# A change to a kernel

A Trainium2 kernel in raw Bass. Each change is traced through the code before it is run; then its result is given, and at the end why.

## The inputs

From the reference program:

~~~python
D_MODEL = 1024
BATCH = 1
SEQ = 1024
DEPTH = 1
DEC_BATCH = 8
DEC_SEQ = 1
PAST_LEN = 2048
PAGE_SIZE = 128
HEAD_DIM = 64
NSA_HEADS = 8
NSA_GROUPS = 2
HPG = NSA_HEADS // NSA_GROUPS
ROT_DIM = HEAD_DIM // 4
ROPE_THETA = 500000.0
CMP_BLK = 32
CMP_STRIDE = 16
CMP_HID = HEAD_DIM
SLC_BLK = 64
N_SEL = 16
WINDOW = 512
Q_BLK = 128
HG_HEADS = 4
HG_FDIM = 128
HG_IDIM = 128
HG_CHUNK = 64
D_FF = 2816
CONV_W = 3
EPS = 1e-6
NEG = -1e30
NSA_WIDTH = NSA_HEADS * HEAD_DIM
KV_WIDTH = NSA_GROUPS * HEAD_DIM
HG_FWIDTH = HG_HEADS * HG_FDIM
HG_IWIDTH = HG_HEADS * HG_IDIM
IN_SPLITS = (NSA_WIDTH, KV_WIDTH, KV_WIDTH, KV_WIDTH, KV_WIDTH, KV_WIDTH, KV_WIDTH, 3 * NSA_HEADS,
             HG_FWIDTH, HG_FWIDTH, HG_IWIDTH, HG_IWIDTH, D_MODEL, D_MODEL)
N_IN = sum(IN_SPLITS)
kernel_name = 'nsa_hgrn2_gated_hybrid_step'
~~~

The reference program's inputs, by name, type and shape:

~~~text
x_prompt: float32 [1, 1024, 1024]
x_sample: float32 [8, 1, 1024]
cache_cmp_k: float32 [1, 160, 128, 2, 64]
cache_cmp_v: float32 [1, 160, 128, 2, 64]
cache_slc_k: float32 [1, 160, 128, 2, 64]
cache_slc_v: float32 [1, 160, 128, 2, 64]
cache_win_k: float32 [1, 8, 512, 2, 64]
cache_win_v: float32 [1, 8, 512, 2, 64]
state_hgrn: float32 [1, 8, 4, 128, 128]
state_ffn_conv: float32 [1, 8, 2, 2816]
page_table: int32 [8, 16]
c_prompt: float32 [1, 1024]
c_sample: float32 [8, 1024]
ada_w: float32 [1, 1024, 6144]
ada_b: float32 [1, 6144]
norm_attn: float32 [1, 1024]
norm_ffn: float32 [1, 1024]
w_in: float32 [1, 1024, 5400]
q_gain: float32 [1, 64]
k_gain: float32 [1, 3, 64]
cmp_w1: float32 [1, 2, 2048, 64]
cmp_w2: float32 [1, 2, 64, 64]
cmp_pe: float32 [1, 2, 32, 64]
hg_lb: float32 [2, 512]
hg_norm: float32 [1, 128]
w_br_nsa: float32 [1, 512, 1024]
w_br_hg: float32 [1, 512, 1024]
w_out: float32 [1, 1024, 1024]
w_up: float32 [1, 1024, 5632]
conv_w: float32 [1, 3, 2816]
conv_b: float32 [1, 2816]
w_down: float32 [1, 2816, 1024]
~~~

## The kernel

This version passes the check below. Parts that the changes do not touch are left out, as marked.

~~~python
import math
import numpy as np
import concourse.bass as bass
import concourse.mybir as mybir
F32 = mybir.dt.float32
F32R = mybir.dt.float32r
BF16 = mybir.dt.bfloat16
I32 = mybir.dt.int32
U32 = mybir.dt.uint32
U8 = mybir.dt.uint8
ALU = mybir.AluOpType
ACT = mybir.ActivationFunctionType
AX = mybir.AxisListType
P = 128
D = 1024
KT = D // P
SEQ = 1024
NB = 8
TOK = SEQ + NB
TT = SEQ // P
CH = TOK // 3
HD = 64
NH = 8
NG = 2
HPG = NH // NG
CMP_STRIDE = 16
NSUB_P = SEQ // CMP_STRIDE
NC_P = NSUB_P - 1
# ... lines 29 to 36 left out
NS_S = PAST // SLC + 1
WIN = 512
HGH = 4
DFF = 2816
FT = DFF // P
EPS = 1e-6
X3 = 4128
# ... lines 44 to 48 left out
class Core:
    pass
class Unit:
    def __init__(self, kind, t, h, lo, n, last):
        self.kind, self.t, self.h, self.lo, self.n, self.last = kind, t, h, lo, n, last
# ... lines 54 to 57 left out
        self.sem, self.base, self.n, self.per = sem, 0, 0, None
    def link(self, eng, ins):
        self.n += 1
        ins.then_inc(self.sem, 1)
        eng.wait_ge(self.sem, self.base + self.n)
    def enter(self, i, per):
        self.before = self.base + self.n
# ... lines 65 to 71 left out
    add = np.zeros((P, 2, P), np.float32)
# ... lines 73 to 106 left out
def allocate(nc):
# ... lines 108 to 122 left out
    s.ring, s.ring_short = region("ring", 8192)
    s.work, s.work_short = region("work", 25904)
    s.ident = sb("ident", [P, P], F32)
    s.identb = sb("identb", [P, P], BF16)
    s.ones = sb("ones", [P, P], F32)
    s.add = sb("add", [P, 2, P], BF16)
# ... lines 129 to 138 left out
    s.psall = nc.alloc_psum_tensor("psall", [P, 8 * 512], F32)
    s.ps = [s.psall[:, 512 * i:512 * (i + 1)] for i in range(8)]
    s.stage_sems = []
    def sem(name):
        s.stage_sems.append(nc.alloc_semaphore(name))
        return s.stage_sems[-1]
    s.sem = sem
# ... lines 146 to 148 left out
    s.oN = view(s.work, 0, 4, TOK)
    s.oH = view(s.work, 4128, 4, TOK)
    s.qT = view(s.work, 8256, 4, TOK)
    s.ksT = view(s.work, 12384, TOK)
    s.kwT = view(s.work, 13416, TOK)
    s.vkv = view(s.work, 14448, TT + 1, 2, P)
    s.vhi = view(s.work, 16752, TT + 1, 512)
    s.gates = view(s.work, 21360, TT + 1, 24)
    s.kcT = view(s.work, 21576, NB + 1, P)
    s.vc = view(s.work, 22728, NB + 1, P)
    return s
def wait(eng, sem, value):
    if not isinstance(value, int) or value > 0:
        eng.wait_ge(sem, value)
def recycle(nc, s):
    nc.clear_and_free_semaphores(s.stage_sems)
    nc.all_engine_barrier()
    s.stage_sems.clear()
def view(t, start, *shape):
    n = 1
    for x in shape:
        n *= x
# ... lines 171 to 177 stand in the diff
def high(eng, hi, src):
    return eng.tensor_copy(hi, src)
def low(eng, lo, src, hi):
    return eng.tensor_tensor(lo, src, hi, ALU.subtract)
def product(pe, out, w, x, first, last):
    pe.matmul(out, w[0], x[0], start=first, stop=False)
    pe.matmul(out, w[0], x[1], start=False, stop=False)
    return pe.matmul(out, w[1], x[0], start=False, stop=last)
class Norm:
    def __init__(self, s, name, A, shift, t, lo, sq, logs, rstd, part, banks):
        self.s, self.A, self.shift, self.t, self.lo = s, A, shift, t, lo
        self.sq, self.logs, self.rstd, self.part, self.banks = sq, logs, rstd, part, banks
        self.squared, self.summed, self.rstd_ready = (s.sem(f"{name}_{x}") for x in ("squared", "summed", "rstd"))
        self.scaled, self.hi_ready, self.ready = (s.sem(f"{name}_{x}") for x in ("scaled", "hi", "ready"))
    def square(self, act, k):
        wait(act, self.summed, k - 1)
        act.activation(self.sq[k % 2], self.s.xT[:, k, :], ACT.Square).then_inc(self.squared, 1)
    def sum(self, pe, k):
        pe.wait_ge(self.squared, k + 1)
        for c in range(3):
            last = pe.matmul(self.s.ps[self.banks[c]][:, 0:CH], self.s.ones[:, :], self.sq[k % 2][:, c * CH:(c + 1) * CH],
                             start=(k == 0), stop=(k == KT - 1))
        last.then_inc(self.summed, 1)
    def root(self, act):
        s = self.s
        act.wait_ge(self.summed, KT)
        for c in range(3):
            last = act.activation(self.logs[:, c * CH:(c + 1) * CH], s.ps[self.banks[c]][:, 0:CH], ACT.Ln,
                                  bias=s.eps[:, 0:1], scale=1.0 / D)
        s.act_chain.link(act, last)
        act.activation(self.rstd, self.logs, ACT.Exp, scale=-0.5).then_inc(self.rstd_ready, 1)
        act.wait_ge(self.rstd_ready, 1)
    def take_high(self, act):
        s = self.s
        for k in range(KT):
            act.wait_ge(self.scaled, k + 1)
            act.activation(s.hT[:, k, 0:SEQ], self.t[:, k, 0:SEQ], ACT.Identity,
                           bias=s.mod[:, self.shift + k, 0:1]).then_inc(self.hi_ready, 1)
    def scale_and_take_low(self, v):
        s, ch, t = self.s, self.s.dve_chain, self.t
        dec = slice(SEQ, TOK)
        part = self.part
        ch.link(v, v.tensor_tensor(part, s.xT[:, :, dec], self.A[:, :, 1:NB + 1], ALU.mult))
# ... lines 221 to 224 left out
        def take_low(k):
            v.wait_ge(self.hi_ready, k + 1)
            v.scalar_tensor_tensor(out=self.lo[:, k, 0:SEQ], in0=t[:, k, 0:SEQ], scalar=s.mod[:, self.shift + k, 0:1],
                                   in1=s.hT[:, k, 0:SEQ], op0=ALU.add, op1=ALU.subtract).then_inc(self.ready, 1)
# ... lines 229 to 234 left out
def stage_modulation(nc, s, T, norm, projections):
    x_tm = view(s.work, 0, TT + 1, D)
    rows = view(s.work, 9216, P)
# ... lines 238 to 250 left out
    with nc.Block() as block:
        @block.sync
        def _(sp):
            sp.dma_start(s.ident[:, :], T["c_ident"]).then_inc(c_in, 16)
            sp.dma_start(c_tm[0:1, :], T["c_prompt"]).then_inc(c_in, 16)
            sp.dma_start(c_tm[1:NB + 1, :], T["c_sample"]).then_inc(c_in, 16)
            for n in range(PANELS):
                wait(sp, panel_used, n - 3)
# ... lines 259 to 267 left out
        def _(act):
            act.dma_start(rows[0:48, :], T["ada_b"][0].rearrange("(r p) -> r p", p=P)).then_inc(x_in, 16)
            act.dma_start(rows[48:56, :], T["norm_attn"][0].rearrange("(r p) -> r p", p=P)).then_inc(x_in, 16)
            act.dma_start(rows[56:64, :], T["norm_ffn"][0].rearrange("(r p) -> r p", p=P)).then_inc(x_in, 16)
            act.dma_start(rows[64:72, :], T["hg_lb"].rearrange("a (r p) -> (a r) p", p=P)).then_inc(x_in, 16)
            act.dma_start(rows[72:73, :], T["hg_norm"]).then_inc(x_in, 16)
# ... lines 274 to 282 left out
            for g in range(1, NGRP, 2):
                t, half = g // 2, g % 2
# ... lines 285 to 295 left out
        def _(pe):
# ... lines 297 to 314 left out
            for g in range(NGRP):
                t, half = g // 2, g % 2
# ... lines 317 to 338 left out
        def _(v):
# ... lines 340 to 353 left out
            for g in range(0, NGRP, 2):
                t, half = g // 2, g % 2
# ... lines 356 to 368 left out
    ch = s.dve_chain
# ... lines 370 to 375 left out
        self.raw = [view(home[g % 2], 4096, KT, w) for g, (_, w) in enumerate(self.groups)]
        self.hi, self.lo = ([short[g % 2](at, KT, w) for g, (_, w) in enumerate(self.groups)] for at in (0, 4096))
# ... lines 378 to 389 left out
def stage_token_major(nc, s, T, weights, norm):
    groups, raw, w_hi, w_lo, w_loaded = weights.groups, weights.raw, weights.hi, weights.lo, weights.loaded
# ... lines 392 to 403 left out
    normed, turned, turn_read = s.sem("t_normed"), s.sem("t_turned"), s.sem("t_turn_read")
# ... lines 405 to 407 left out
    with nc.Block() as block:
# ... lines 409 to 448 left out
            def turn(u):
                g, t = u // NT, u % NT
                if u < 0 or g > 2:
                    return
                n = rows_of(t)
                pe.wait_ge(normed, u + 1)
                if u >= 2:
                    pe.wait_ge(turn_read, u - 1)
                out = s.ps[6 + u % 2]
                if g == 0:
                    for j in range(HPG):
                        last = pe.transpose(out[:, j * P:j * P + n], qn[u % 3][0:n, j * P:(j + 1) * P],
                                            s.ident[0:n, 0:n])
                else:
                    at = 256 if g == 1 else 0
                    last = pe.transpose(out[:, 0:n], qn[u % 3][0:n, at:at + P], s.ident[0:n, 0:n])
                last.then_inc(turned, 1)
# ... lines 466 to 543 left out
        def _(v):
# ... lines 545 to 551 left out
            for u in range(3 * NT):
# ... lines 553 to 558 left out
                if g == 0:
                    kinds, heads, gain, out = NG, HPG, 0, qn[u % 3]
                elif g == 1:
                    kinds, heads, gain, out = 2, NG, 1, qn[u % 3]
                else:
                    kinds, heads, gain, out = 1, NG, 3, qn[u % 3]
# ... lines 565 to 572 left out
                shape = (n, kinds, heads, HD)
# ... lines 574 to 601 left out
def stage_compress(nc, s, T):
    rows = [view(s.ring, 2048 * a, CMP_STRIDE, P) for a in range(2)]
    pairs = [view(s.ring, 4096 + 2048 * a, NG, 8, P) for a in range(2)]
# ... lines 605 to 618 left out
    turned, mixed, made = s.sem("c_turned"), s.sem("c_mixed"), s.sem("c_made")
# ... lines 620 to 644 left out
    with nc.Block() as block:
        @block.sync
        def _(sp):
# ... lines 648 to 657 left out
            for a, src in enumerate((T["p_ck"], T["p_cv"])):
                sp.dma_start(rows[a][0:NSUB_P].rearrange("p t c -> p (t c)"),
                             src[0, 0].rearrange("(n t) g d -> n (t g d)", t=CMP_STRIDE)).then_inc(prompt_in[a], 16)
        @block.gpsimd
        def _(pool):
            pool.wait_ge(idx_ready, 1)
            for b in range(NB):
                for a, src in enumerate((T["cache_cmp_k"], T["cache_cmp_v"])):
                    pool.wait_ge(turned, 4 * (2 * b + a) + 4)
# ... lines 667 to 671 left out
        def _(pe):
            pe.wait_ge(small, 160)
            pe.transpose(s.ps[6][:, 0:32], pe_rows[0:32, :], s.ident[0:32, 0:32]).then_inc(pe_terms, 1)
# ... lines 675 to 682 left out
            def turn(q, a, n):
                pe.wait_ge(*((prompt_in[a], 16) if isinstance(q, int) and q == 0 else (rows_in[a], 16 * q)))
                for bank in range(4):
                    wait(pe, evac_a if bank % 2 else evac_v, 2 * (2 * q + a - 1) + bank // 2 + 1)
                    for j in range(4):
                        last = pe.transpose(s.ps[bank][:, j * P:j * P + n], rows[a][0:n, 4 * bank + j, :],
                                            s.ident[0:n, 0:n])
                    last.then_inc(turned, 1)
            def mix(q, a, n):
                pe.wait_ge(evac_a, 2 * (2 * q + a) + 2)
                pe.wait_ge(evac_v, 2 * (2 * q + a) + 2)
                wait(pe, summed, 2 * q + a - 1)
# ... lines 695 to 698 left out
            def make(q, a, n):
                m = n - 1
                pe.wait_ge(gelu, 2 * q + a + 1)
                wait(pe, placed, 2 * q + a - 1)
# ... lines 703 to 711 left out
        def evacuate(eng, copy, done, banks):
            def run(q, a, n):
                wait(eng, mixed, 2 * q + a - 1)
                for bank in banks:
                    eng.wait_ge(turned, 4 * (2 * q + a) + bank + 1)
                    src = view(s.ps[bank], 0, 2, 2, P)
# ... lines 718 to 724 left out
        def _(act):
            act.wait_ge(pe_terms, 1)
            def lift_gelu(q, a, n):
                m = n - 1
                act.wait_ge(mixed, 2 * q + a + 1)
                wait(act, summed, 2 * q + a - 1)
                src = view(s.ps[4 + a], 0, NG, P)
                act.activation(lifted[a][0:HD, :, 0:m], src[HD:P, :, 1:n], ACT.Identity,
                               bias=pe_h[0:HD, a:a + 1]).then_inc(lift, 1)
                act.wait_ge(summed, 2 * q + a + 1)
                wait(act, made, 2 * q + a - 1)
                act.activation(act_h[a][0:HD, :, 0:m], hid[a][0:HD, :, 0:m], ACT.Gelu_apprx_tanh).then_inc(gelu, 1)
            act.wait_ge(pe_read, 2)
            pipeline(act, evacuate(act, lambda o, i: act.activation(o, i, ACT.Copy), evac_a, (1, 3)), lift_gelu, nothing)
        @block.vector
        def _(v):
# ... lines 741 to 746 left out
            v.tensor_copy(view(s.work, X3 + 256, 32), s.ps[6][:, 0:32]).then_inc(pe_read, 1)
            v.wait_ge(pe_terms, 2)
            v.tensor_copy(pe_h[0:HD, :], s.ps[7][0:HD, 0:2]).then_inc(pe_read, 1)
            def add(q, a, n):
                m = n - 1
                v.wait_ge(lift, 2 * q + a + 1)
                wait(v, gelu, 2 * q + a - 1)
                src = view(s.ps[4 + a], 0, NG, P)
                v.tensor_tensor(hid[a][0:HD, :, 0:m], src[0:HD, :, 0:m], lifted[a][0:HD, :, 0:m],
                                ALU.add).then_inc(summed, 1)
            def place(q, a, n):
                m = n - 1
                v.wait_ge(made, 2 * q + a + 1)
                if a == 0:
                    keys = s.kcT.rearrange("p q n -> p (q n)")
                    for g in range(NG):
                        half = slice(g * HD, (g + 1) * HD)
                        last = v.tensor_copy(keys[half, bass.ds(q * P, m)], s.ps[6][half, g * P:g * P + m])
                else:
                    values = s.vc.rearrange("p q n -> p (q n)")
                    last = v.tensor_copy(values[0:m, bass.ds(q * P, P)], s.ps[7][0:m, 0:P])
# ... lines 768 to 822 stand in the diff
            sp.dma_start(cmp_add_f, T["c_cmp_add"]).then_inc(masks_in, 16)
# ... lines 824 to 999 stand in the diff
    buf = [view(s.ring, 2048 * i, 16, P) for i in range(BUFS)]
    of = [(b + 2) % BUFS for b in range(NB)]
    win_keys = [view(s.ring, 512 * b, 4, P) for b in range(NB)]
    win_vals = [view(s.ring, 4096 + 512 * b, 4, P) for b in range(NB)]
    keysT = [view(s.work, 8256 + 2048 * i, 16, P) for i in range(2)]
    win_keysT = [view(s.work, 8256 + 512 * b, 4, P) for b in range(NB)]
    scT = view(s.work, 12384, 16, ROWS)
    prT = view(s.work, 13408, 16, ROWS)
    win_scT, win_prT = view(s.work, 15544, 4, ROWS), view(s.work, 15800, 4, ROWS)
    rows = view(s.work, X3, 2048)[0:ROWS]
    Y = X3 + 2048
    qbd = view(s.work, Y, ROWS)
    knew = view(s.work, Y + 64, 2, NB)
    gate = view(s.work, Y + 80, 3)[0:ROWS]
    own = view(s.work, Y + 88, NB)[0:ROWS]
    over = view(s.work, Y + 96, NS_S)
# ... lines 1016 to 1020 left out
    grp = view(s.work, Y + 448, NB * NG)
# ... lines 1022 to 1031 left out
    turned, evac_v, evac_a = s.sem("d_turned"), s.sem("d_evac_v"), s.sem("d_evac_a")
# ... lines 1033 to 1036 left out
    o_rows = view(s.work, X3, NB, P)[0:NH]
    O = s.psall[0:NH, 6 * 512:8 * 512].rearrange("p (b c) -> p b c", c=P)
    with nc.Block() as block:
        @block.sync
        def _(sp):
            for b in range(NB):
                sp.dma_start(win_keys[b], T["cache_win_k"][0, b].rearrange("(p t) g d -> p t (g d)", t=4)).then_inc(wk_in, 16)
            sp.dma_start(gate, T["gate_rows"].rearrange("b (h c) -> (b h) c", c=3)).then_inc(small, 16)
# ... lines 1045 to 1051 left out
        def _(pool):
            def gather(src, b):
                pool.indirect_dma_start(
                    out=buf[of[b]].rearrange("p t c -> p (t c)"), out_offset=None,
                    in_=src[0].rearrange("n (j t) g d -> (n j) (t g d)", t=CMP_STRIDE),
                    in_offset=bass.IndirectOffsetOnAxis(ap=s.gidx[:, b:b + 1], axis=0)).then_inc(buf_in[of[b]], 16)
            for b in range(NB):
                if b >= 2:
                    pool.wait_ge(turned, 4 * (b - 1))
                gather(T["cache_slc_k"], b)
            for b in range(NB):
                if b < BUFS:
                    pool.wait_ge(turned, NB + 4 * (b + BUFS + 1))
# ... lines 1065 to 1068 left out
        def _(pe):
# ... lines 1070 to 1076 left out
            def turn_keys(src, chunks, first):
                for c in range(chunks):
                    for k in range(4):
                        last = pe.transpose(s.ps[(first + c) % 4][:, k * P:(k + 1) * P], src[:, 4 * c + k, :], s.ident[:, :])
                    last.then_inc(turned, 1)
# ... lines 1082 to 1120 left out
            steps = (compressed_rows, compressed_weights, importance, window_rows, window_weights)
# ... lines 1122 to 1155 left out
            head = lambda w, b: w[:, b * NH:(b + 1) * NH]
# ... lines 1157 to 1187 left out
        def _(act):
            ch = s.act_chain
            exps = [0]
# ... lines 1191 to 1197 left out
            copy = lambda o, i: act.activation(o, i, ACT.Copy)
# ... lines 1199 to 1324 left out
    raw = [view(s.ring, 2048 * i + 1024, KT, P) for i in range(2)]
# ... lines 1326 to 1331 left out
    X = [view(s.work, 21360 + 1024 * i, SEQ) for i in range(2)]
    AT = view(s.work, 23408, TT, P)
    kdT = view(s.work, 24432, TT, P)
    o_tm = view(s.work, 21360 + 1024, TT, P)
    masks = view(s.work, 25456, 256).bitcast(U8).rearrange("p (l n) -> p l n", l=8)
    st = view(s.work, 25712, 192)
    lb, om, e2, most = (st[:, 4 * i:4 * i + 4] for i in (0, 1, 2, 4))
    dec, dec_d, ssq, rstd, lnv = (st[:, 24 + 8 * i:32 + 8 * i] for i in range(5))
    od, sqd, lnd, rstd_d, part = (st[:, 64 + 8 * i:72 + 8 * i] for i in range(5))
# ... lines 1341 to 1345 left out
    diff, exped, x_ready = s.sem("g_diff"), s.sem("g_exped"), s.sem("g_x_ready")
# ... lines 1347 to 1637 left out
        self.raw = [view(t, at + 2048, 2, KT, P) for t, at in ((s.ring, 0), (s.work, 16512))]
        self.hi, self.lo = ([short(at + o, 2, KT, P) for short, at in ((s.ring_short, 0), (s.work_short, 16512))]
                            for o in (0, 2048))
# ... lines 1641 to 1643 left out
        for branch, c in enumerate((C_GA, C_GB)):
# ... lines 1645 to 1649 left out
    raw, w_hi, w_lo, loaded = gate_weights.raw, gate_weights.hi, gate_weights.lo, gate_weights.loaded
# ... lines 1651 to 1653 left out
    part = view(s.work, 23696, TOK)
# ... lines 1655 to 1769 left out
    raw = [view(s.ring, 2048 * i + 1024, KT, P) for i in range(2)]
    w_hi, w_lo = ([s.ring_short(2048 * i + at, KT, P) for i in range(2)] for at in (0, 1024))
    part = view(s.ring, 4096, NB)
# ... lines 1773 to 1859 left out
        self.raw = [view(s.ring, 4096 * f + 2048, 2, KT, P) for f in range(2)]
        self.split = [[s.ring_short(4096 * f + 2048 * i, 2, KT, P) for i in range(2)] for f in range(2)]
        self.rows = view(s.work, 19208, DFF)
# ... lines 1863 to 1866 left out
        for part in range(2):
# ... lines 1868 to 1875 left out
    hi, lo = s.hT, s.work_short(0, KT, TOK)
# ... lines 1877 to 1883 left out
    rows = up_weights.rows
# ... lines 1885 to 1892 left out
    buf_out, turned, copied, out = s.sem("f_buf_out"), s.sem("f_turned"), s.sem("f_copied"), s.sem("f_out")
# ... lines 1894 to 1896 left out
    def groups(eng, body, per=None, ch=None):
# ... lines 1898 to 2127 left out
    turned, done = s.sem("o_turned"), [s.sem("o_done_v"), s.sem("o_done_a")]
# ... lines 2129 to 2203 left out
    for name, shape in _OUTS:
# ... lines 2205 to 2215 left out
~~~

## The check

Each version is built for the chip and then run in the instruction-level simulator with its race detector on. The run must end, and the outputs must be finite and agree with the reference within bounds. A version can fail by a data race, a semaphore race, a deadlock, NaN or inf, wrong values, a read of memory that it has not written, or a refusal by the build. The simulator fills memory that was never written with NaN and refuses most reads of bytes that still belong to an earlier tile. The race detector takes semaphore waits and drains, with what follows from them, as order. Queue order serves between TensorE's matmuls and transposes, except in the row-tile case below; on another engine it does not order a compute instruction's write after an earlier compute instruction's read, whatever the distance. It also counts as data races, when nothing orders them, two engines on one PSUM bank and 32-partition quadrant, reads included; two matmuls from different row tiles of one tiling mode into one bank and quadrant; and two Pool instructions in which different Q7 cores both read or both write the same 16 partitions, the cores being counted from each operand's start partition. A wait on an engine's compute instruction covers its earlier compute instructions. Most reads of SBUF or PSUM bytes last written under another tensor's name are refused, padding included.

## Change 1, to the kernel above

~~~diff
--- before.py
+++ after.py
@@ -171,7 +171,7 @@
     v = t[:, start:start + n]
     if len(shape) == 1:
         return v
-    names = "abcd"[:len(shape)]
+    names = "abcdef"[:len(shape)]
     return v.rearrange(f"p ({' '.join(names)}) -> p {' '.join(names)}", **dict(zip(names, shape)))
 def bc(ap, shape):
     return ap.to_broadcast(list(shape))
@@ -768,55 +768,88 @@
                 last.then_inc(placed, 1)
             pipeline(v, evacuate(v, v.tensor_copy, evac_v, (0, 2)), add, place)
 def stage_prompt_attention(nc, s, T):
-    prob = [view(s.ring, 1024 * i, 1024) for i in range(2)]
-    probT = [view(s.ring, 2048 + 1024 * i, 1024) for i in range(2)]
-    o_tm = [view(s.ring, 4096 + 512 * i, 512) for i in range(2)]
-    part = view(s.ring, 5120, 512)
-    top = view(s.ring, 5632, 2, 8)
-    total = view(s.ring, 5648, 4, 8)
-    coef = view(s.ring, 5680, 8)
+    PROB = 6656
+    prob = view(s.ring, 0, PROB)
+    cmp_prob = view(s.ring, PROB, NH, HD)
+    kx = [s.ring_short(PROB + 512, SEQ), s.work_short(24136, SEQ)]
+    ka = [s.work_short(12384, SEQ), s.work_short(13416, SEQ)]
+    k_raw = [s.ksT, s.kwT]
+    split_T = [[s.work_short(1024 * i + 512 * part, 512) for part in range(2)] for i in range(3)]
+    cmp_mul = view(s.work, 3072, TT, HD)
+    o_low = view(s.work, 3584, 512)
+    HALF = TT // 2
+    values = [s.work_short(at, HALF, 2, NG, 2, HD) for at in (X3, 14448)]
+    v_late = view(s.work, 0, HALF, 2, P)
+    q_split = [[s.work_short(6176 + 1024 * i + 512 * part, HPG, P) for part in range(2)] for i in range(2)]
     cmp_add = view(s.work, 23880, 256).bitcast(BF16).rearrange("p (t n) -> p t n", t=TT)
-    cmp_add_f = view(s.ring, 6144, TT, HD)
-    cmp_mul = view(s.ring, 6656, TT, HD)
+    cmp_add_f = view(s.ring, 0, TT, HD)
+    vc_short = s.work_short(25160, NG, 2, HD)
+    top = view(s.work, 25416, 4)
+    total = view(s.work, 25420, 4, HPG)
+    recip = view(s.work, 25436, 4, HPG)
+    cmp_top = view(s.work, 25452, NH)
+    cmp_total = view(s.work, 25460, NH)
+    k_rounded = s.ring_short(2048, 2, SEQ)
     score = [s.psall[:, 1024 * i:1024 * (i + 1)] for i in range(2)]
     turn_ps = [s.ps[4], s.ps[5]]
     out_ps = [s.ps[6], s.ps[7]]
     masks_in, mask_cast, window_out = s.sem("a_masks"), s.sem("a_mask_cast"), s.sem("a_window_out")
-    scored, maxed, exped, masked = s.sem("a_scored"), s.sem("a_maxed"), s.sem("a_exped"), s.sem("a_masked")
-    turned, pv, combined = s.sem("a_turned"), s.sem("a_pv"), s.sem("a_combined")
-    moved = [s.sem("a_moved_v"), s.sem("a_moved_a")]
-    units = []
+    v_high, v_low, v_copied, k_round, k_low_x, k_low_a, k_high = (
+        s.sem(f"a_{n}") for n in ("v_high", "v_low", "v_copied", "k_round", "k_low_x", "k_low_a", "k_high"))
+    vc_high, vc_split = s.sem("a_vc_high"), s.sem("a_vc_split")
+    q_high_p, q_high_a, q_low_p, q_low_v = (s.sem(f"a_{n}") for n in ("q_high_p", "q_high_a", "q_low_p", "q_low_v"))
+    scored, maxed, exped, inverted, normed = (s.sem(f"a_{n}") for n in ("scored", "maxed", "exped", "inverted", "normed"))
+    cmp_masked, cmp_inverted, cmp_normed = s.sem("a_cmp_masked"), s.sem("a_cmp_inverted"), s.sem("a_cmp_normed")
+    turned, high_done, low_done, pv = s.sem("a_turned"), s.sem("a_high"), s.sem("a_low"), s.sem("a_pv")
+    o_half, o_done, o_moved = s.sem("a_o_half"), s.sem("a_o_done"), [s.sem(f"a_o_moved_{e}") for e in "pav"]
+    units, tiles, items = [], [], []
+    at = 0
     for t in range(TT):
-        units.append(Unit(kind=0, t=t, h=0, lo=0, n=TT // 2, last=True))
-        for kind in (1, 2):
-            for h in range(NH):
-                lo = 0 if kind == 1 else max(0, t - WIN // P)
-                units.append(Unit(kind=kind, t=t, h=h, lo=lo, n=t + 1 - lo, last=h == NH - 1))
-        if t:
-            units.insert(len(units) - 8, Unit(kind=3, t=t - 1, h=0, lo=0, n=4, last=False))
-    units.append(Unit(kind=3, t=TT - 1, h=0, lo=0, n=4, last=False))
-    chunk = real = 0
-    for u in units:
-        u.chunks = []
-        width = 8 if u.kind == 0 else u.n
-        for c0 in range(0, width, 4):
-            u.chunks.append((chunk, c0, min(4, width - c0)))
-            chunk += 1
-        u.branch = 3 * u.t + u.kind
-        if u.kind < 3:
-            u.i = real
-            real += 1
-    scored_units = [u for u in units if u.kind < 3]
-    def done_chunks(c):
-        return c // 2 + 1
-    def steps():
-        ahead = 2
-        for u in units:
-            nxt = None
-            if u.kind < 3:
-                nxt = scored_units[ahead] if ahead < len(scored_units) else None
-                ahead += 1
-            yield u, nxt
+        for g in range(NG):
+            for kind in (1, 2):
+                u = Core()
+                u.t, u.g, u.kind, u.pair = t, g, kind, 2 * t + g
+                u.lo = 0 if kind == 1 else max(0, t - WIN // P)
+                u.n = t + 1 - u.lo
+                u.index, u.first = len(units), len(tiles)
+                keys = ([None] if kind == 2 else []) + list(range(u.lo, t + 1))
+                for c in keys:
+                    tiles.append((u, c))
+                u.last = len(tiles) - 1
+                size = HPG * u.n * P
+                at = 0 if at + size > PROB else at
+                u.at, u.end = at, at + size
+                at += size
+                u.freed = max([w.last + 1 for w in units if w.at < u.end and u.at < w.end], default=0)
+                u.items = ([("cmp", u, 0)] if kind == 2 and g == 0 else []) + [("head", u, j) for j in range(HPG)]
+                items += u.items
+                units.append(u)
+    number = {(kind, u.index, j): i for i, (kind, u, j) in enumerate(items)}
+    pair_items = [max(number[x[0], x[1].index, x[2]] for u in units if u.pair == p for x in u.items) for p in range(2 * TT)]
+    pair_first = [min(u.first for u in units if u.pair == p) for p in range(2 * TT)]
+    pair_last = [max(u.last for u in units if u.pair == p) for p in range(2 * TT)]
+    heads_before = [sum(k == "head" for k, _, _ in items[:i]) for i in range(len(items) + 1)]
+    plan = []
+    AHEAD = 7
+    nxt, q_next = 0, 2
+    for i, (u, c) in enumerate(tiles):
+        if q_next < 2 * TT and pair_items[q_next - 2] < nxt:
+            plan.append(("queries", q_next))
+            q_next += 1
+        for k in range(2 * HPG):
+            if nxt == len(items):
+                break
+            new = items[nxt][1]
+            if not (new.index <= u.index or (k < 2 and new.first <= i + AHEAD and new.freed <= i)):
+                break
+            assert new.pair < q_next
+            plan.append(("score", nxt))
+            nxt += 1
+        plan.append(("tile", i))
+    def place(u):
+        return 512 - P * ((u.n + 1) // 2) if u.n > 4 else 0
+    def probability(u, j):
+        return prob[:, u.at + j * u.n * P:u.at + (j + 1) * u.n * P]
     with nc.Block() as block:
         @block.sync
         def _(sp):
@@ -824,176 +857,293 @@
             sp.dma_start(cmp_mul, T["c_cmp_mul"]).then_inc(masks_in, 16)
         @block.gpsimd
         def _(pool):
+            for kind in range(2):
+                pool.tensor_copy(kx[kind][HD:P, :], k_raw[kind][HD:P, 0:SEQ]).then_inc(k_round, 1)
+                pool.tensor_copy(k_rounded[0:HD, kind, :], k_raw[kind][0:HD, 0:SEQ]).then_inc(k_round, 1)
+            def queries(p):
+                g, cols, buf = p % 2, slice(p // 2 * P, (p // 2 + 1) * P), q_split[p % 2]
+                half = slice(g * HD, (g + 1) * HD)
+                if p >= 2:
+                    pool.wait_ge(scored, pair_items[p - 2] + 1)
+                pool.tensor_copy(buf[0][half], s.qT[half, :, cols]).then_inc(q_high_p, 1)
+                pool.wait_ge(q_high_p, p + 1)
+                pool.tensor_tensor(buf[1][half], s.qT[half, :, cols], buf[0][half], ALU.subtract).then_inc(q_low_p, 1)
+                pool.wait_ge(q_low_p, p + 1)
+            def normalise(i):
+                kind, u, j = items[i]
+                if kind == "cmp":
+                    pool.wait_ge(exped, i + 1)
+                    pool.tensor_tensor(cmp_prob, cmp_prob, bc(cmp_mul[:, u.t, :].unsqueeze(1), (P, NH, HD)),
+                                       ALU.mult).then_inc(cmp_masked, 1)
+                    pool.wait_ge(cmp_inverted, u.t + 1)
+                    pool.tensor_tensor(cmp_prob, cmp_prob, bc(cmp_total.unsqueeze(2), (P, NH, HD)),
+                                       ALU.mult).then_inc(cmp_normed, 1)
+                    return
+                column = (u.g * HPG + j) * 3 + u.kind
+                pool.wait_ge(inverted, heads_before[i] + 1)
+                p = probability(u, j)
+                pool.tensor_scalar(p, p, recip[:, u.index % 4, j:j + 1], s.gates[:, u.t, column:column + 1],
+                                   ALU.mult, ALU.mult).then_inc(normed, 1)
+            queries(0)
+            queries(1)
+            pool.wait_ge(k_round, 4)
+            for part, raw in enumerate((s.vkv[:, 0:HALF], v_late)):
+                pool.wait_ge(v_high, part + 1)
+                heads = raw.rearrange("p c k (g d) -> p (c k) g d", g=NG)
+                packed = values[part].rearrange("p c k g x d -> p (c k) g x d")
+                pool.tensor_tensor(packed[:, :, :, 0, :], heads, packed[:, :, :, 1, :], ALU.subtract).then_inc(v_low, 1)
             for new, old in ((T["s_wk"], T["cache_win_k"]), (T["s_wv"], T["cache_win_v"])):
                 pool.dma_start(new[0, :, 0:WIN - 1].rearrange("b t g d -> b (t g d)"),
                                old[0, :, 1:WIN].rearrange("b t g d -> b (t g d)")).then_inc(window_out, 16)
+            heads = cmps = 0
+            for what, i in plan:
+                if what == "queries":
+                    pool.wait_ge(v_low, 2)
+                    wait(pool, normed, heads)
+                    wait(pool, cmp_normed, cmps)
+                    queries(i)
+                elif what == "score":
+                    normalise(i)
+                    heads += items[i][0] == "head"
+                    cmps += items[i][0] == "cmp"
+            pool.wait_ge(o_done, 2 * TT)
+            pool.tensor_copy(s.oN[:, 3, 0:SEQ], s.qT[:, 3, 0:SEQ]).then_inc(o_moved[0], 1)
+            pool.wait_ge(o_moved[0], 1)
             pool.wait_ge(window_out, 32)
         @block.tensor
         def _(pe):
-            def scores(u):
-                wait(pe, exped, u.i - 1)
-                ps = score[u.i % 2]
-                if u.kind == 0:
+            def scores(i):
+                kind, u, j = items[i]
+                wait(pe, exped, i - 1)
+                ps, cols = score[i % 2], slice(u.t * P, (u.t + 1) * P)
+                if kind == "cmp":
                     for g in range(NG):
                         pe.matmul(ps[:, 512 * g:512 * g + 256], s.identb[:, :],
                                   bc(cmp_add[:, u.t, :].unsqueeze(1), (P, HPG, HD)), start=True, stop=False)
+                    for h in range(HPG):
+                        for g in range(NG):
+                            last = pe.matmul(ps[:, 512 * g + h * HD:512 * g + h * HD + NC_P],
+                                             s.qT[g * HD:(g + 1) * HD, h, cols],
+                                             s.kcT[g * HD:(g + 1) * HD, 0, 0:NC_P], start=False, stop=(h == HPG - 1))
+                    last.then_inc(scored, 1)
+                    return
+                pe.wait_ge(q_low_p, u.pair + 1)
+                pe.wait_ge(q_low_v, u.pair + 1)
+                keys = (kx if u.g else ka)[u.kind - 1]
+                q_hi, q_lo = (part[:, j, :] for part in q_split[u.pair % 2])
+                begin = place(u)
+                for c0, c1 in ((0, u.n),) if u.n <= 4 else ((0, (u.n + 1) // 2), ((u.n + 1) // 2, u.n)):
+                    diag, far = c1 == u.n, u.kind == 2 and u.t >= WIN // P and c0 == 0
+                    out = ps[:, begin + c0 * P:begin + c1 * P]
+                    moving = keys[:, (u.lo + c0) * P:(u.lo + c1) * P]
+                    pe.matmul(out, q_hi, moving, start=True, stop=False)
+                    last = pe.matmul(out, q_lo, moving, start=False, stop=not (diag or far))
+                    if far:
+                        last = pe.matmul(ps[:, begin:begin + P], s.identb[:, :], s.add[:, 1, :], start=False, stop=not diag)
+                    if diag:
+                        last = pe.matmul(ps[:, begin + (u.n - 1) * P:begin + u.n * P], s.identb[:, :], s.add[:, 0, :],
+                                         start=False, stop=True)
+                last.then_inc(scored, 1)
+            def turn(i):
+                u, c = tiles[i]
+                if i == u.first:
+                    pe.wait_ge(normed, HPG * (u.index + 1))
+                wait(pe, low_done, i - 1)
+                if c is None:
+                    pe.wait_ge(cmp_normed, u.t + 1)
                     for j in range(HPG):
-                        for g in range(NG):
-                            last = pe.matmul(ps[:, 512 * g + j * HD:512 * g + j * HD + NC_P],
-                                             s.qT[g * HD:(g + 1) * HD, j, u.t * P:(u.t + 1) * P],
-                                             s.kcT[g * HD:(g + 1) * HD, 0, 0:NC_P], start=False,
-                                             stop=(j == HPG - 1))
+                        last = pe.transpose(turn_ps[i % 2][0:NC_P, j * P:(j + 1) * P],
+                                            cmp_prob[:, u.g * HPG + j, 0:NC_P], s.ident[:, :])
                 else:
-                    g, j = u.h // HPG, u.h % HPG
-                    keys = s.ksT if u.kind == 1 else s.kwT
-                    for c0 in range(0, u.n, 4):
-                        c1 = min(u.n, c0 + 4)
-                        diag = c1 == u.n
-                        far = u.kind == 2 and u.t >= WIN // P and c0 == 0
-                        last = pe.matmul(ps[:, c0 * P:c1 * P], s.qT[g * HD:(g + 1) * HD, j, u.t * P:(u.t + 1) * P],
-                                         keys[g * HD:(g + 1) * HD, (u.lo + c0) * P:(u.lo + c1) * P],
-                                         start=True, stop=not (diag or far))
-                        if far:
-                            last = pe.matmul(ps[:, 0:P], s.identb[:, :], s.add[:, 1, :], start=False, stop=not diag)
-                        if diag:
-                            last = pe.matmul(ps[:, (u.n - 1) * P:u.n * P], s.identb[:, :], s.add[:, 0, :],
-                                             start=False, stop=True)
-                last.then_inc(scored, 1)
+                    for j in range(HPG):
+                        last = pe.transpose(turn_ps[i % 2][:, j * P:(j + 1) * P],
+                                            probability(u, j)[:, (c - u.lo) * P:(c - u.lo + 1) * P], s.ident[:, :])
+                last.then_inc(turned, 1)
+            def weigh(i):
+                u, c = tiles[i]
+                pe.wait_ge(low_done, i + 1)
+                if i == pair_first[u.pair]:
+                    wait(pe, o_done, u.pair - 1)
+                rows = NC_P if c is None else P
+                if c is None:
+                    pe.wait_ge(vc_split, 1)
+                    kept = vc_short[0:NC_P, u.g].rearrange("p x d -> p (x d)")
+                else:
+                    pe.wait_ge(v_low, c // HALF + 1)
+                    kept = values[c // HALF][:, c % HALF, u.kind - 1, u.g].rearrange("p x d -> p (x d)")
+                for part in range(2):
+                    last = pe.matmul(out_ps[u.pair % 2], kept, split_T[i % 3][part][0:rows],
+                                     start=(i == pair_first[u.pair] and part == 0),
+                                     stop=(i == pair_last[u.pair] and part == 1))
+                last.then_inc(pv, 1)
             pe.wait_ge(mask_cast, 1)
-            scores(scored_units[0])
-            scores(scored_units[1])
-            for u, nxt in steps():
-                if u.kind == 3:
-                    pe.wait_ge(combined, 3 * u.t + 3)
-                elif u.kind == 0:
-                    pe.wait_ge(masked, u.t + 1)
-                else:
-                    pe.wait_ge(exped, u.i + 1)
-                for c, c0, n in u.chunks:
-                    wait(pe, moved[c % 2], done_chunks(c) - 1)
-                    out = turn_ps[c % 2]
-                    for k in range(n):
-                        if u.kind == 0:
-                            h = c0 + k
-                            last = pe.transpose(out[0:NC_P, k * P:(k + 1) * P], prob[u.i % 2][:, h * HD:h * HD + NC_P],
-                                                s.ident[:, :])
-                        else:
-                            src = o_tm[u.t % 2] if u.kind == 3 else prob[u.i % 2]
-                            last = pe.transpose(out[:, k * P:(k + 1) * P], src[:, (c0 + k) * P:(c0 + k + 1) * P],
-                                                s.ident[:, :])
-                    last.then_inc(turned, 1)
-                if nxt:
-                    scores(nxt)
-                if u.kind == 3:
-                    continue
-                for c, c0, n in u.chunks:
-                    pe.wait_ge(moved[c % 2], done_chunks(c))
-                out = out_ps[u.branch % 2]
-                if u.h == 0:
-                    wait(pe, combined, u.branch - 1)
-                if u.kind == 0:
-                    for h in range(NH):
-                        g = h // HPG
-                        last = pe.matmul(out[:, h * HD:(h + 1) * HD], probT[u.i % 2][0:NC_P, h * P:(h + 1) * P],
-                                         s.vc[0:NC_P, 0, g * HD:(g + 1) * HD], start=True, stop=True)
-                else:
-                    g = u.h // HPG
-                    for k in range(u.n):
-                        last = pe.matmul(out[:, u.h * HD:(u.h + 1) * HD], probT[u.i % 2][:, k * P:(k + 1) * P],
-                                         s.vkv[:, u.lo + k, u.kind - 1, g * HD:(g + 1) * HD],
-                                         start=(k == 0), stop=(k == u.n - 1))
-                last.then_inc(pv, 1)
-        def copy_chunks(eng, copy, which, u):
-            for c, c0, n in u.chunks:
-                if c % 2 != which:
-                    continue
-                eng.wait_ge(turned, c + 1)
-                if u.kind == 3:
-                    copy(s.oN[:, :, u.t * P:(u.t + 1) * P], view(turn_ps[which], 0, 4, P)).then_inc(moved[which], 1)
-                    continue
-                wait(eng, pv, u.i - 1)
-                rows = NC_P if u.kind == 0 else P
-                copy(probT[u.i % 2][0:rows, c0 * P:(c0 + n) * P],
-                     turn_ps[which][0:rows, 0:n * P]).then_inc(moved[which], 1)
+            pe.wait_ge(k_high, 2)
+            for what, i in plan:
+                if what == "score":
+                    scores(i)
+                elif what == "tile":
+                    turn(i)
+                    if i >= 2:
+                        weigh(i - 2)
+            weigh(len(tiles) - 2)
+            weigh(len(tiles) - 1)
         @block.scalar
         def _(act):
-            def exps(u):
-                act.wait_ge(maxed, u.i + 1)
-                if u.kind == 0:
-                    act.activation(prob[u.i % 2][:, 0:512], prob[u.i % 2][:, 0:512], ACT.Exp).then_inc(exped, 1)
-                else:
-                    before = [w for w in scored_units if w.i == u.i - 2]
-                    if before:
-                        act.wait_ge(turned, before[0].chunks[-1][0] + 1)
-                    act.activation(prob[u.i % 2][:, 0:u.n * P], score[u.i % 2][:, 0:u.n * P], ACT.Exp,
-                                   bias=top[:, u.i % 2, 0:1],
-                                   accum_out=total[:, u.branch % 4, u.h:u.h + 1]).then_inc(exped, 1)
-            exps(scored_units[0])
-            exps(scored_units[1])
-            for u, nxt in steps():
-                copy_chunks(act, lambda o, i: act.activation(o, i, ACT.Copy), 1, u)
-                if nxt:
-                    exps(nxt)
+            def queries(p):
+                g, cols, buf = p % 2, slice(p // 2 * P, (p // 2 + 1) * P), q_split[p % 2]
+                half, other = slice(g * HD, (g + 1) * HD), slice((1 - g) * HD, (2 - g) * HD)
+                if p >= 2:
+                    act.wait_ge(scored, pair_items[p - 2] + 1)
+                act.activation(buf[0][other], s.qT[half, :, cols], ACT.Copy).then_inc(q_high_a, 1)
+            def exponent(i):
+                kind, u, j = items[i]
+                act.wait_ge(maxed, i + 1)
+                if kind == "cmp":
+                    flat = cmp_prob.rearrange("p h n -> p (h n)")
+                    act.activation(flat, flat, ACT.Exp).then_inc(exped, 1)
+                    return
+                wait(act, turned, u.freed)
+                if u.index >= 4:
+                    act.wait_ge(inverted, HPG * (u.index - 4) + j + 1)
+                begin = place(u)
+                act.activation(probability(u, j), score[i % 2][:, begin:begin + u.n * P], ACT.Exp, bias=top[:, i % 4:i % 4 + 1],
+                               accum_out=total[:, u.index % 4, j:j + 1]).then_inc(exped, 1)
+            def high_part(i):
+                u, c = tiles[i]
+                rows = NC_P if c is None else P
+                act.wait_ge(turned, i + 1)
+                wait(act, pv, i - 2)
+                act.activation(split_T[i % 3][0][0:rows], turn_ps[i % 2][0:rows, :], ACT.Copy).then_inc(high_done, 1)
+            def lower_half(p):
+                act.wait_ge(pv, pair_last[p] + 1)
+                wait(act, o_done, p)
+                act.activation(o_low[0:HD], out_ps[p % 2][HD:P, :], ACT.Copy).then_inc(o_half, 1)
+            queries(0)
+            queries(1)
+            act.activation(vc_short[0:NC_P, :, 1, :], s.vc[0:NC_P, 0, :].rearrange("p (g d) -> p g d", g=NG),
+                           ACT.Copy).then_inc(vc_high, 1)
+            for kind in range(2):
+                act.wait_ge(k_low_a, kind + 1)
+                act.activation(ka[kind][0:HD, :], k_rounded[0:HD, kind, :], ACT.Copy).then_inc(k_high, 1)
+            act.activation(v_late, s.vkv[:, HALF:TT], ACT.Copy).then_inc(v_copied, 1)
+            for part, raw in enumerate((s.vkv[:, 0:HALF], v_late)):
+                act.wait_ge(v_copied, 1)
+                wait(act, v_low, part)
+                heads = raw.rearrange("p c k (g d) -> p (c k) g d", g=NG)
+                packed = values[part].rearrange("p c k g x d -> p (c k) g x d")
+                act.activation(packed[:, :, :, 1, :], heads, ACT.Copy).then_inc(v_high, 1)
+            act.wait_ge(mask_cast, 1)
+            act.wait_ge(v_low, 2)
+            waiting = []
+            for what, i in plan:
+                if what == "queries":
+                    queries(i)
+                elif what == "score":
+                    if len(waiting) == 2:
+                        exponent(waiting.pop(0))
+                    waiting.append(i)
+                elif what == "tile":
+                    while waiting and items[waiting[0]][1].index <= tiles[i][0].index:
+                        exponent(waiting.pop(0))
+                    high_part(i)
+                    while waiting:
+                        exponent(waiting.pop(0))
+                    if i >= 2 and i - 2 in pair_last:
+                        lower_half(pair_last.index(i - 2))
+            lower_half(2 * TT - 1)
+            act.wait_ge(o_done, 2 * TT)
+            act.activation(s.oN[:, 2, 0:SEQ], s.qT[:, 2, 0:SEQ], ACT.Copy).then_inc(o_moved[1], 1)
+            act.wait_ge(o_moved[1], 1)
         @block.vector
         def _(v):
             ch = s.dve_chain
-            def maxima(u):
-                v.wait_ge(scored, u.i + 1)
-                ps, pr = score[u.i % 2], prob[u.i % 2]
-                wait(v, exped, u.i - 1)
-                if u.kind:
-                    v.tensor_reduce(top[:, u.i % 2, 0:1], ps[:, 0:u.n * P], AX.X, ALU.max,
+            def queries(p):
+                g, cols, buf = p % 2, slice(p // 2 * P, (p // 2 + 1) * P), q_split[p % 2]
+                half, other = slice(g * HD, (g + 1) * HD), slice((1 - g) * HD, (2 - g) * HD)
+                v.wait_ge(q_high_p, p + 1)
+                if p >= 2:
+                    v.wait_ge(scored, pair_items[p - 2] + 1)
+                v.tensor_tensor(buf[1][other], s.qT[half, :, cols], buf[0][half], ALU.subtract).then_inc(q_low_v, 1)
+            def maximum(i):
+                kind, u, j = items[i]
+                v.wait_ge(scored, i + 1)
+                wait(v, exped, i - 3)
+                if kind == "head":
+                    begin = place(u)
+                    v.tensor_reduce(top[:, i % 4:i % 4 + 1], score[i % 2][:, begin:begin + u.n * P], AX.X, ALU.max,
                                     negate=True).then_inc(maxed, 1)
                     return
-                before = [w for w in scored_units if w.i == u.i - 2]
-                if before:
-                    v.wait_ge(turned, before[0].chunks[-1][0] + 1)
-                by_group = lambda x: x.rearrange("p (g j n) -> p g j n", g=NG, n=HD)
-                heads = ps.rearrange("p (g j n) -> p g j n", g=NG, n=HD)[:, :, 0:HPG]
-                most = top[:, u.i % 2, :].rearrange("p (g j) -> p g j", g=NG)
+                if u.t:
+                    old = units[u.index - 2]
+                    v.wait_ge(turned, old.first + 1)
+                heads = score[i % 2].rearrange("p (g j n) -> p g j n", g=NG, n=HD)[:, :, 0:HPG]
+                most = cmp_top.rearrange("p (g j) -> p g j", g=NG)
                 ch.link(v, v.tensor_reduce(most, heads, AX.X, ALU.max))
-                v.tensor_tensor(by_group(pr[:, 0:512]), heads, bc(most.unsqueeze(3), (P, NG, HPG, HD)),
-                                ALU.subtract).then_inc(maxed, 1)
-                v.wait_ge(exped, u.i + 1)
-                e = pr[:, 0:512].rearrange("p (h n) -> p h n", h=NH)
-                ch.link(v, v.tensor_tensor(e, e, bc(cmp_mul[:, u.t, :].unsqueeze(1), (P, NH, HD)), ALU.mult))
-                ch.link(v, v.tensor_reduce(total[:, u.branch % 4, :], e, AX.X, ALU.add))
-                v.tensor_scalar(total[:, u.branch % 4, :], total[:, u.branch % 4, :], 1e-30, None,
-                                ALU.max).then_inc(masked, 1)
-            def combine(u):
-                v.wait_ge(pv, u.i + 1)
-                ch.link(v, v.reciprocal(coef, total[:, u.branch % 4, :]))
-                gate = s.gates[:, u.t, :].rearrange("p (h c) -> p h c", c=3)[:, :, u.kind]
-                ch.link(v, v.tensor_tensor(coef, coef, gate, ALU.mult))
-                src = out_ps[u.branch % 2].rearrange("p (g j d) -> p g j d", g=NG, d=HD)
-                pairs = lambda x: x.rearrange("p (j g d) -> p g j d", g=NG, d=HD)
-                by = bc(coef.rearrange("p (g j) -> p g j", g=NG).unsqueeze(3), (P, NG, HPG, HD))
-                if u.kind == 0:
-                    if u.t >= 2:
-                        old = [w for w in units if w.kind == 3 and w.t == u.t - 2][0]
-                        v.wait_ge(turned, old.chunks[-1][0] + 1)
-                    v.tensor_tensor(pairs(o_tm[u.t % 2]), src, by, ALU.mult).then_inc(combined, 1)
-                else:
-                    v.wait_ge(combined, u.branch)
-                    ch.link(v, v.tensor_tensor(pairs(part), src, by, ALU.mult))
-                    v.tensor_tensor(o_tm[u.t % 2], o_tm[u.t % 2], part, ALU.add).then_inc(combined, 1)
+                v.tensor_tensor(cmp_prob.rearrange("p (g j) n -> p g j n", g=NG), heads,
+                                bc(most.unsqueeze(3), (P, NG, HPG, HD)), ALU.subtract).then_inc(maxed, 1)
+            def invert(i):
+                kind, u, j = items[i]
+                if kind == "head":
+                    v.wait_ge(exped, i + 1)
+                    if u.index >= 4:
+                        v.wait_ge(normed, HPG * (u.index - 4) + j + 1)
+                    v.reciprocal(recip[:, u.index % 4, j:j + 1], total[:, u.index % 4, j:j + 1]).then_inc(inverted, 1)
+                    return
+                v.wait_ge(cmp_masked, u.t + 1)
+                wait(v, cmp_normed, u.t)
+                gate = s.gates[:, u.t, :].rearrange("p (h c) -> p h c", c=3)[:, :, 0]
+                ch.link(v, v.tensor_reduce(cmp_total, cmp_prob, AX.X, ALU.add))
+                ch.link(v, v.tensor_scalar(cmp_total, cmp_total, 1e-30, None, ALU.max))
+                ch.link(v, v.reciprocal(cmp_total, cmp_total))
+                v.tensor_tensor(cmp_total, cmp_total, gate, ALU.mult).then_inc(cmp_inverted, 1)
+            def low_part(i):
+                u, c = tiles[i]
+                rows = NC_P if c is None else P
+                v.wait_ge(high_done, i + 1)
+                hi, lo = (x[0:rows] for x in split_T[i % 3])
+                v.tensor_tensor(lo, turn_ps[i % 2][0:rows, :], hi, ALU.subtract).then_inc(low_done, 1)
+            def gather(p):
+                g, cols = p % 2, slice(p // 2 * P, (p // 2 + 1) * P)
+                v.wait_ge(o_half, p + 1)
+                v.tensor_tensor(s.qT[g * HD:(g + 1) * HD, :, cols], view(out_ps[p % 2], 0, HPG, P)[0:HD],
+                                o_low[0:HD].rearrange("p (j n) -> p j n", j=HPG), ALU.add).then_inc(o_done, 1)
+            for kind in range(2):
+                v.wait_ge(k_round, 2 * kind + 1)
+                v.tensor_tensor(kx[kind][0:HD, :], k_raw[kind][HD:P, 0:SEQ], kx[kind][HD:P, :],
+                                ALU.subtract).then_inc(k_low_x, 1)
+                v.wait_ge(k_round, 2 * kind + 2)
+                v.wait_ge(k_low_x, kind + 1)
+                v.tensor_tensor(ka[kind][HD:P, :], k_raw[kind][0:HD, 0:SEQ], k_rounded[0:HD, kind, :],
+                                ALU.subtract).then_inc(k_low_a, 1)
+            queries(0)
+            queries(1)
             v.wait_ge(masks_in, 32)
             v.tensor_copy(cmp_add, cmp_add_f).then_inc(mask_cast, 1)
-            maxima(scored_units[0])
-            maxima(scored_units[1])
-            pending = None
-            for u, nxt in steps():
-                copy_chunks(v, v.tensor_copy, 0, u)
-                if nxt:
-                    maxima(nxt)
-                if pending:
-                    combine(pending)
-                    pending = None
-                if u.last:
-                    pending = u
-                    if u.kind == 2 and u.t == TT - 1:
-                        combine(u)
-                        pending = None
+            v.wait_ge(vc_high, 1)
+            v.tensor_tensor(vc_short[0:NC_P, :, 0, :], s.vc[0:NC_P, 0, :].rearrange("p (g d) -> p g d", g=NG),
+                            vc_short[0:NC_P, :, 1, :], ALU.subtract).then_inc(vc_split, 1)
+            waiting = []
+            for what, i in plan:
+                if what == "queries":
+                    queries(i)
+                elif what == "score":
+                    maximum(i)
+                    waiting.append(i)
+                elif what == "tile":
+                    mine = [w for w in waiting if items[w][1].index <= tiles[i][0].index]
+                    waiting = [w for w in waiting if w not in mine]
+                    for w in mine:
+                        invert(w)
+                    low_part(i)
+                    for w in waiting:
+                        invert(w)
+                    waiting = []
+                    if i >= 2 and i - 2 in pair_last:
+                        gather(pair_last.index(i - 2))
+            gather(2 * TT - 1)
+            v.wait_ge(o_done, 2 * TT)
+            v.tensor_copy(s.oN[:, 0:2, 0:SEQ], s.qT[:, 0:2, 0:SEQ]).then_inc(o_moved[2], 1)
+            v.wait_ge(o_moved[2], 1)
 def stage_decode_attention(nc, s, T):
     ROWS = NB * NH
     BUFS = 4
~~~

### Trace

1. Hunks in order.
 - `view`: axis names now reach six.
 - Buffers: `prob` is ring 0..6656, `cmp_prob` 6656..7168, `kx[0]` 7168..8192. `k_rounded` (2048..4096) and `cmp_add_f` (0..512) lie under `prob`. In work: `split_T` 0..3072, `cmp_mul` 3072, `o_low` 3584..4096, `values` 4128 and 14448, `q_split` 6176..8224, `ka` over `ksT`/`kwT`, `kx[1]` 24136, `vc_short` 25160, small columns to 25468.
 - New semaphores, and a static `plan`.
 - Pool: key rounding, query halves, value lows, normalising. PE: split scores, `turn`, `weigh`. ACT: exps, high parts, `lower_half`. DVE: maxima, reciprocals, lows, `gather`. Final copies into `oN`.

2. Space. `work_short(6176 + 1024 * i + 512 * part, HPG, P)` holds 512 elements at spacing 512, so a short element takes one 4-byte word. The last query buffer ends at 8224, below `qT` at 8256. `kx[0]` ends at exactly 8192. `vc_short` takes 25160..25416 and `cmp_total` ends at 25468, below 25904. `values[1]` ends at 16496, where decode row 8 of `vkv` begins; `ka` covers 1024 columns and spares the decode columns. The body of `region` is left out.

3. Keys. Does `ka` destroy raw keys too early? DVE reads `k_raw[HD:P]` for `kx`, waits `k_low_x`, then writes `ka[HD:P]`; Pool's copy of that half is covered by `k_round >= 2*kind+1`. ACT overwrites `ka[0:HD]` after `k_low_a`, which follows both readers of the lower half. PE waits `k_high >= 2`, which carries `kx` with it. ACT's later exps write over `k_rounded`, and ACT queue order would not order that against its own reads; the chain `k_high` → PE `scored` → `maxed` does.

4. Values. `v_late` saves chunks 4..7 and ACT waits `v_copied`. For `values[1]`, ACT waits `v_low >= 1`, so both readers of chunks 0..3 are done. Pool's write there follows `v_high >= 2`. `split_T[0]` lands on `v_late` only after `act.wait_ge(v_low, 2)`. Columns 0..63 of the stationary operand are low and 64..127 high, and `gather` adds the two output halves.

5. Pool cores. Half-partition operations start at 0 or 64, full ones at 0, so partitions 64..79 would be served by different cores. `pool.wait_ge(k_round, 4)` and the wait on `q_low_p` come before the full-width value operations. Planned `queries` wait `v_low`, `normed` and `cmp_normed` first, and end on `q_low_p`. No mixed pair is left open.

6. Queries. ACT writes `buf[0][other]` and increments `q_high_a`, yet no line waits on it: PE waits `q_low_p` and `q_low_v`, and DVE waits `q_high_p` only. Does PE read an unfinished half? For pairs 0 and 1, `k_high` comes from ACT instructions queued after both, so it covers them. Later pairs need the plan.

7. Plan by hand. Items: pair 0 is 0..8, pair 1 is 9..16, pair 2 is 17..25, pair 3 is 26..33. Tiles: units 0..3 start at 0, 1, 3, 4; units 4..7 at 6, 8, 11, 13.
 - Trip 0 scores 0..3; trip 1 scores 4..8.
 - Trip 2 issues queries(2), then 9,10; trip 3 scores 11,12; trip 4 scores 13..16.
 - Trip 5 issues queries(3), then 17,18, the first of pair 2.
 By the end of trip 4 PE has run `weigh(2)`, which waits `low_done >= 3`; that needs `high_done >= 3`, from ACT's `high_part(2)`, queued after queries(2). Covered, through this chain with no trip to spare.
 - Trips 6, 7, 8 take 19..20, 21..22, 23..25; trip 9 reaches 26, four trips after queries(3).

8. Other trips. The cover through `low_done` needs the first score of pair p at least three trips after queries(p). Pair p-1 has eight or more items, and at most one can be scored in the trip before queries(p). The seven left at two a trip fill three trips and reach pair p no sooner than the third after. A forced burst is limited to the current unit: four, then two and two of the next unit, again three trips. Only a one-tile unit shortens this, which is t=0, already counted. The missing wait is therefore closed by the pipeline's depth.

9. `cmp_prob` reuse. DVE waits `turned >= old.first + 1`, the group-1 None tile of t-1. Could that tile follow the score in the plan, a deadlock? t=1: item 21 is scored at trip 7, tile 4. t=2: item 38 at trip 15, tile 13. For t>=3 the distance between the firsts is min(t,5)+t+2 >= 8, against `AHEAD = 7`, so the tile precedes it.

10. Probability ring. Units 0..7 fill 6144 words; unit 8 wraps to 0..1536 with `freed` 4. The largest is 4096, at t=7, and fits. ACT waits `turned >= freed`; early scoring demands `freed <= i`, and a forced unit's older overlaps ended before its own first tile. `total`, `recip` and `top` reuse is held by `inverted`, `normed` and `exped`.

11. PSUM. `place` gives n=5 a start of 128: chunks 128..512 and 512..768, each inside one bank. Score banks are re-used after `exped`, which follows the DVE read. `turn_ps` goes PE, ACT, DVE, then `low_done`. `out_ps` is read by ACT, then by DVE after `o_half`, and PE waits `o_done`. One group per output bank has one `start`, so no bits are cleared midway. `gather` has one PSUM input.

12. Progress. DVE inverts the current unit before `low_part` and the ahead items after it, while ACT runs exps in the same order. Pool takes items in ascending order, so a unit's normalising never stands behind a later unit's. `lower_half(p)` follows the trip in which PE runs `weigh(pair_last)`. No cycle shows.

13. Tail. `gather` writes `qT[g half, j, cols]` after the readers of that pair; the layout is what `oN` held before. The copies into `oN` overlay `split_T`, `cmp_mul` and `o_low` after `o_done >= 16`, which follows all `pv`. Decode puts `keysT` over `qT`, so it must run later; its `oN` columns are not lost.

14. Weighing. The riskiest access is PE's read of ACT's half of `q_split`, with `q_high_a` unwaited; `wait(pe, low_done, i - 1)` and `pe.wait_ge(low_done, i + 1)` close it through `high_done`. The left-out `region` and the stage order stay as doubts. A pass is the forecast.

Verdict before the run: it passes the check (chance of passing: 77 in 100).

### Result

The version passed the check. It also gave the right result on a Trainium2 chip.

## Why change 1 passed

A near version failed with a semaphore race:

~~~text
SemaphoreRace: DVE (I-7229) waits for semaphore $167 a_k_split >= 2, which can be met by DVE (I-7226) (incremented it to 2) and also by Activation (I-6208) (incremented it to 3): on hardware the wait may pass after either.
~~~

From that version to this one (the hunks that bear on the fault; 9 others are left out):

~~~diff
--- before.py
+++ after.py
@@ -795,6 +795,6 @@
     out_ps = [s.ps[6], s.ps[7]]
     masks_in, mask_cast, window_out = s.sem("a_masks"), s.sem("a_mask_cast"), s.sem("a_window_out")
-    v_high, v_low, v_copied, k_round, k_low_a, k_split = (
-        s.sem(f"a_{n}") for n in ("v_high", "v_low", "v_copied", "k_round", "k_low_a", "k_split"))
+    v_high, v_low, v_copied, k_round, k_low_x, k_low_a, k_high = (
+        s.sem(f"a_{n}") for n in ("v_high", "v_low", "v_copied", "k_round", "k_low_x", "k_low_a", "k_high"))
     vc_high, vc_split = s.sem("a_vc_high"), s.sem("a_vc_split")
     q_high_p, q_high_a, q_low_p, q_low_v = (s.sem(f"a_{n}") for n in ("q_high_p", "q_high_a", "q_low_p", "q_low_v"))
@@ -971,5 +978,5 @@
                 last.then_inc(pv, 1)
             pe.wait_ge(mask_cast, 1)
-            pe.wait_ge(k_split, 4)
+            pe.wait_ge(k_high, 2)
             for what, i in plan:
                 if what == "score":
@@ -1018,5 +1025,5 @@
             for kind in range(2):
                 act.wait_ge(k_low_a, kind + 1)
-                act.activation(ka[kind][0:HD, :], k_rounded[0:HD, kind, :], ACT.Copy).then_inc(k_split, 1)
+                act.activation(ka[kind][0:HD, :], k_rounded[0:HD, kind, :], ACT.Copy).then_inc(k_high, 1)
             act.activation(v_late, s.vkv[:, HALF:TT], ACT.Copy).then_inc(v_copied, 1)
             for part, raw in enumerate((s.vkv[:, 0:HALF], v_late)):
@@ -1104,7 +1111,7 @@
                 v.wait_ge(k_round, 2 * kind + 1)
                 v.tensor_tensor(kx[kind][0:HD, :], k_raw[kind][HD:P, 0:SEQ], kx[kind][HD:P, :],
-                                ALU.subtract).then_inc(k_split, 1)
+                                ALU.subtract).then_inc(k_low_x, 1)
                 v.wait_ge(k_round, 2 * kind + 2)
-                v.wait_ge(k_split, kind + 1)
+                v.wait_ge(k_low_x, kind + 1)
                 v.tensor_tensor(ka[kind][HD:P, :], k_raw[kind][0:HD, 0:SEQ], k_rounded[0:HD, kind, :],
                                 ALU.subtract).then_inc(k_low_a, 1)
~~~

The easiest place to break is the in-place key split. `ka` lies over `s.ksT` and `s.kwT`, so DVE reads `k_raw[kind][HD:P, 0:SEQ]` for `kx` and then writes `ka[kind][HD:P, :]` over those bytes. The checker does not take DVE queue order as ordering that write after that read. The line that orders it is `v.wait_ge(k_low_x, kind + 1)`.

In the near version the wait was on `k_split`, which the DVE subtract and the ACT copy into `ka[kind][0:HD, :]` both incremented. After `k_low_a` reached 1, ACT could add its first increment while DVE's second `kx` subtract was unfinished. The message names this: DVE (I-7229) waits for 2, which DVE (I-7226) or Activation (I-6208) can supply.

The rule comes from the message: a wait must not be one that an increment it did not count can also meet, unless that increment is ordered after the wait or after the increments that the wait counted. Here only DVE increments `k_low_x` and only ACT increments `k_high`.

`pe.wait_ge(k_high, 2)` still covers everything the old count of 4 did. ACT's second copy follows `k_low_a` 2, and the DVE write behind that follows `k_low_x` 2. Whether the near version's early pass would corrupt keys on a chip was not run.

The trace in hindsight. The forecast was right. Step 3 decided it for the keys: it followed `k_low_x` to the overwrite and `k_low_a` to ACT's half. It did not ask which engines increment each semaphore, which is the near version's fault; that rests on separate names here. Steps 6 to 8 closed the unwaited `q_high_a` through `high_done`, and the recount gives the same plan: queries(2) at trip 2, item 17 at trip 5, three trips apart. Step 9's tile 4 and tile 13 also recount. The remarks on `region` in step 2 and on stage order in step 13 rested on left-out lines; the simulator and chip passes turned up no fault there.

To carry over. When a split or in-place rewrite is spread over several engines, list for every semaphore which engines increment it, and check that each intermediate wait value can be reached only through the instruction it is meant to follow.
